# A change to a kernel

A Trainium2 kernel in Tile. Each change is traced through the code before it is run; then its result is given, and at the end why.

## The inputs

From the reference program:

~~~python
D_MODEL = 1024
BATCH = 1
SEQ = 2048
DEPTH = 1
DEC_BATCH = 1
DEC_SEQ = 1024
PAST_LEN = 128
MIX_WIDTH = D_MODEL
FOURIER_WIDTH = MIX_WIDTH // 2
FOURIER_GROUP_DIM = 128
FOURIER_GROUPS = FOURIER_WIDTH // FOURIER_GROUP_DIM
SGU_WIDTH = MIX_WIDTH - FOURIER_WIDTH
SGU_HEAD_DIM = 128
SGU_HEADS = SGU_WIDTH // SGU_HEAD_DIM
CHUNK = 128
IN_COLS = FOURIER_WIDTH + 2 * SGU_WIDTH
D_FF = 2816
CONV_WIDTH = 3
EPS = 1e-6
kernel_name = "fnet_gmlp_hybrid_encoder"
_drawn_inputs = setup_inputs
def setup_inputs(seed: int = 0) -> dict:
    key = jax.random.key(seed)
    ks = jax.random.split(key, 16)
    f32 = jnp.float32
    nrm = lambda k, shp, sc: jax.random.normal(k, shp, f32) * sc
    gain = lambda k, shp: 1.0 + 0.05 * jax.random.normal(k, shp, f32)
    return {
        "x_prompt": jax.random.normal(ks[0], (BATCH, SEQ, D_MODEL), f32),
        "x_sample": jax.random.normal(ks[1], (DEC_BATCH, DEC_SEQ, D_MODEL), f32),
        "pre_mix_norm": gain(ks[2], (DEPTH, D_MODEL)),
        "w_in": nrm(ks[3], (DEPTH, D_MODEL, IN_COLS), D_MODEL ** -0.5),
        "sgu_norm": gain(ks[4], (DEPTH, SGU_HEADS, SGU_HEAD_DIM)),
        "w_spatial": nrm(ks[5], (DEPTH, SGU_HEADS, CHUNK, CHUNK), CHUNK ** -0.5),
        "b_spatial": nrm(ks[6], (DEPTH, SGU_HEADS, CHUNK), 0.02),
        "w_out": nrm(ks[7], (DEPTH, MIX_WIDTH, D_MODEL), MIX_WIDTH ** -0.5),
        "post_mix_norm": gain(ks[8], (DEPTH, D_MODEL)),
        "pre_ffn_norm": gain(ks[9], (DEPTH, D_MODEL)),
        "w_up": nrm(ks[10], (DEPTH, D_MODEL, 2 * D_FF), D_MODEL ** -0.5),
        "conv_w": nrm(ks[11], (DEPTH, CONV_WIDTH, 2 * D_FF), CONV_WIDTH ** -0.5),
        "conv_b": nrm(ks[12], (DEPTH, 2 * D_FF), 0.02),
        "w_down": nrm(ks[13], (DEPTH, D_FF, D_MODEL), D_FF ** -0.5),
        "post_ffn_norm": gain(ks[14], (DEPTH, D_MODEL)),
    }
def setup_inputs(seed=0):
    import zlib
    import numpy as np
    out = dict(_drawn_inputs(seed))
    spreads = {}
    factors = {'b_spatial': 4.877, 'conv_b': 3.523}
    for name, (base, spread) in spreads.items():
        noise = np.random.default_rng([zlib.crc32(name.encode()), seed]).standard_normal(out[name].shape)
        drawn = base * np.exp(spread * noise) if base else spread * noise
        out[name] = __import__('jax').numpy.asarray(drawn.astype(out[name].dtype))
    for name, factor in factors.items():
        out[name] = (out[name] * factor).astype(out[name].dtype)
    return out
~~~

## The kernel

This version passes the check below. Parts that the changes do not touch are left out, as marked.

~~~python
import math
from collections import defaultdict
from contextlib import ExitStack
import numpy as np
import concourse.bass as bass
import concourse.tile as tile
from concourse import mybir
from concourse._compat import with_exitstack
F32 = mybir.dt.float32
F32R = mybir.dt.float32r
I32 = mybir.dt.int32
AF = mybir.ActivationFunctionType
ALU = mybir.AluOpType
D = 1024
FF = 2816
NFT = FF // 128
EPS = 1e-6
NT = 3072
SEQS = (2048, 1024)
TOK0 = (0, 2048)
def _tiles(b, par, kt):
    if b == 0:
        return 4 * par + kt, 8 + 4 * par + kt
    return 16 + 4 * par + kt, 16 + 4 * par + 2 + kt
# ... lines 25 to 31 left out
):
    nc = tc.nc
    U = ctx.enter_context(tc.tile_pool(name="u", bufs=43))
    H = ctx.enter_context(tc.tile_pool(name="h", bufs=14))
    C = ctx.enter_context(tc.tile_pool(name="c", bufs=1))
    S = ctx.enter_context(tc.tile_pool(name="s", bufs=3))
    def unit(name, dt=F32, shape=(128, 1024)):
        return U.tile(list(shape), dt, tag="u", name=name)
    def half(name, dt=F32, shape=(128, 512)):
        return H.tile(list(shape), dt, tag="h", name=name)
    consts = []
    def const(name, src, shape):
        t = C.tile(list(shape), F32, name=name, tag=name)
        consts.append((t, src))
        return t
    def const_load():
        for t, src in consts:
            nc.sync.dma_start(t, src)
        consts.clear()
    z_d = tc.dram_tile([24, 128, 512], F32, name="z_d")
    gT_d = tc.dram_tile([128, 4, NT], F32, name="gT_d")
    x1_d = tc.dram_tile([24, 128, D], F32, name="x1_d")
    xo_d = tc.dram_tile([3, 7, 128, 4, 512], F32, name="xo_d")
    wo_d = tc.dram_tile([4, NFT // 2, 128, 512], F32, name="wo_d")
    g_d = tc.dram_tile([128, NFT, NT], F32, name="g_d")
    c_d = tc.dram_tile([24, 128, 2, 512], F32, name="c_d")
    ws_d = tc.dram_tile([NFT, 4, 128, 512], F32, name="ws_d")
    gpre = const("gpre", g_pre, [128, 8])
    idt = const("idt", ident, [128, 128])
    jt = const("jt", jrev, [128, 128])
    gpf = const("gpf", g_pf, [128, 8])
    bsp = const("bsp", b_sp, [128, 4])
    cwt = const("cwt", cw, [128, 2 * NFT, 3])
    cbt = const("cbt", cb, [128, 2 * NFT])
    vec = nc.vector
    power = C.tile([128, 8], F32, name="power")
    nc.gpsimd.memset(power, -0.5)
    class Rsqrt:
        def __init__(self, ss, k, n, name, out=None):
            v = S.tile([128, k], F32, tag=f"nv{k}", name=f"{name}_v")
            self.y = S.tile([128, k], F32, tag=f"ny{k}", name=f"{name}_y") if out is None else out
            nc.gpsimd.tensor_scalar(v, ss, 1.0 / n, EPS, op0=ALU.mult, op1=ALU.add)
            nc.gpsimd.tensor_tensor(self.y, v, power[:, :k], op=ALU.pow)
        def col(self, i):
            return self.y[:, i : i + 1]
    def split(src, h, l, eng=None):
        nc.scalar.copy(h, src)
        (eng or vec).tensor_tensor(l, src, h.bitcast(F32), op=ALU.subtract)
    def split_scaled(src, col, h, l):
        nc.scalar.mul(h, src, col)
        vec.scalar_tensor_tensor(l, src, col, h.bitcast(F32), op0=ALU.mult, op1=ALU.subtract)
    PS = ctx.enter_context(tc.tile_pool(name="ps", bufs=8, space=bass.MemoryType.PSUM))
    def bank(name):
        return PS.tile([128, 512], F32, tag="b", name=name)
    events = defaultdict(list)
    LOAD, PREP, MM, OUT, STORE = range(5)
    def at(slot, order, fn, *args):
        events[slot].append((order, len(events[slot]), fn, args))
    B11, B21, T4, T2, T3, T1, B22 = range(7)
    def right_sums(t1, b11, b12, b21, b22, last=True):
        nc.gpsimd.tensor_tensor(t1, b12, b11, op=ALU.subtract)
        nc.gpsimd.tensor_tensor(b12, b22, b12, op=ALU.subtract)
        nc.gpsimd.tensor_tensor(b11, b12, b11, op=ALU.add)
        if last:
            nc.gpsimd.tensor_tensor(b21, b11, b21, op=ALU.subtract)
    class Stage:
        def __init__(self, name, n, srcs):
            self.name, self.n, self.srcs = name, n, srcs
            self.raw, self.op = {}, [None] * 7
        def load(self, j, parts=(0, 2)):
            for a in parts:
                m = min(2, self.n - a)
                if m > 0:
                    r = unit(f"sr{self.name}{j}{a}", F32, (128, 2, 512))
                    self.srcs(j, a, m, r)
                    self.raw.setdefault(j, []).extend(r[:, i] for i in range(m))
        def prep(self, j, ks=range(4)):
            for k in ks:
                if k >= self.n:
                    return
                r = self.raw[j][k]
                t = unit(f"so{self.name}{j}{k}", F32R, (128, 2, 512))
                nc.scalar.copy(t[:, 0], r)
                eng = vec if k % 2 == 0 or self.name[0] == 'w' or self.name == 'x0' and j in (B11, T2) else nc.gpsimd
                eng.tensor_tensor(t[:, 1], r, t[:, 0].bitcast(F32), op=ALU.subtract)
                self.raw[j][k] = None
                self.op[j] = (self.op[j] or []) + [t]
    class Step:
        POOL = ()
        ORDER = tuple(range(7))
        LEAD = 2
        CHAIN = ()
        def __init__(self, stage, nm):
            self.stage, self.nm, self.n = stage, nm, stage.n
            self.w, self.p = {}, {}
        def load(self):
            self.raw = [unit(f"ra{i}{self.nm}", F32, (128, 8, 128))[:, : 2 * self.n] for i in range(2)]
            self.fetch()
        def sums(self):
            n = self.n
            a11, a12 = self.raw[0][:, :n], self.raw[0][:, n:]
            a21, a22 = self.raw[1][:, :n], self.raw[1][:, n:]
            s1, s2, s3, s4 = (half(f"s{i}{self.nm}", F32, (128, 4, 128))[:, :n] for i in range(4))
            nc.gpsimd.tensor_tensor(s1, a21, a22, op=ALU.add)
            nc.gpsimd.tensor_tensor(s2, s1, a11, op=ALU.subtract)
            nc.gpsimd.tensor_tensor(s3, a11, a21, op=ALU.subtract)
            nc.gpsimd.tensor_tensor(s4, a12, s2, op=ALU.subtract)
            self.left = [a11, a12, a22, s2, s3, s1, s4]
        def prep(self, j):
            if j < 3:
                n = self.n
                src = (self.raw[0][:, :n], self.raw[0][:, n:], self.raw[1][:, n:])[j]
            else:
                src = self.left[j]
            t = unit(f"w{j}{self.nm}", F32R, (128, 2, 4, 128))[:, :, : self.n]
            split(src, t[:, 0], t[:, 1], nc.gpsimd if j in self.POOL else None)
            self.w[j] = t
        def mm(self, j):
            chained = j in self.CHAIN[1:]
            ps = self.p[j] = self.p[self.CHAIN[0]] if chained else bank(f"p{j}{self.nm}")
            w, op, n = self.w.pop(j), self.stage.op[j], self.n
            for k in range(n):
                for a, b in ((0, 0), (0, 1), (1, 0)):
                    nc.tensor.matmul(
                        ps, lhsT=w[:, a, k], rhs=op[k][:, b], start=k == 0 and a + b == 0 and not chained,
                        stop=k == n - 1 and a == 1, skip_group_check=j in self.CHAIN,
                    )
        def post(self, j):
            p, nm = self.p, self.nm
            if j == 0:
                self.u = half(f"u{nm}")
                nc.scalar.copy(self.u, p[0])
            elif j == 1:
                self.c11 = half(f"c11{nm}")
                vec.tensor_add(self.c11, self.u, p[1])
            elif j == 3:
                vec.tensor_add(self.u, self.u, p[3])
            elif j == 4:
                self.c21 = half(f"c21{nm}")
                vec.tensor_add(self.c21, self.u, p[4])
            elif j == 5:
                self.c22 = half(f"c22{nm}")
                vec.tensor_add(self.c22, self.c21, p[5])
                vec.tensor_sub(self.c21, self.c21, p[2])
                vec.tensor_add(self.u, self.u, p[5])
            elif j == 6:
                vec.tensor_add(self.u, self.u, p[6])
                self.c12 = self.u
        def quads(self, i):
            return (self.c21, self.c22) if i else (self.c11, self.c12)
    def place(s, step, which=None):
        step.s0, step.by = (s, 1) if which is None else (s + which, 2)
    def pos(step, k):
        return step.s0 + min(k, 0) + step.by * min(max(k, 0), 6) + max(k - 6, 0)
    def steps(step, ahead=2):
        at(pos(step, -6), LOAD, step.load)
        at(pos(step, -ahead), PREP - 0.2, step.sums)
        products(step)
    def products(step):
        for i, j in enumerate(step.ORDER):
            at(pos(step, i) - step.LEAD, PREP, step.prep, j)
            at(pos(step, i), MM, step.mm, j)
            at(pos(step, i), OUT, step.post, j)
    def turnover(s, stage, order=tuple(range(7)), lead=6, span=10):
        for n in range(28):
            j, k = order[n // 4], n % 4
            d = s - lead + n * span // 28
            if k % 2 == 0:
                at(d - 3, LOAD, stage.load, j, (k,))
            at(d, PREP + 0.1, stage.prep, j, (k,))
    rd = const("rd", rdft, [128, 128])
    gsg = half("gsg")
    wsp = unit("wsp", F32R, (128, 2, 4, 128))
    wsh, wsl = wsp[:, 0], wsp[:, 1]
    rall = C.tile([128, 24], F32, name="rall")
# ... lines 207 to 209 left out
    def wft_load(q):
        wft.append(unit(f"wft{q}", F32, (128, 4, 256)))
        nc.sync.dma_start(wft[q], wfT[:, :, q * 256 : q * 256 + 256])
    def ws_load():
        raws["ws"] = half("wsr", F32, (128, 4, 128))
        nc.sync.dma_start(raws["ws"], wsT)
        nc.sync.dma_start(gsg, g_sgu)
    def ws_split():
        split(raws.pop("ws"), wsh, wsl)
# ... lines 219 to 234 left out
    def wf_store():
        for e in range(2):
            for i in range(4):
                nc.sync.dma_start(wf_d[e, i], wf[e][i].bitcast(F32).rearrange("p k n -> p (k n)"))
    def wf_reload(i):
        for e in range(2):
            wf[e][i] = unit(f"wg{e}{i}", F32R, (128, 2, 512))
            nc.sync.dma_start(wf[e][i].bitcast(F32).rearrange("p k n -> p (k n)"), wf_d[e, i])
    stats = {}
    class Stat:
        def __init__(self, pr):
            self.pr, self.xc = pr, []
            stats[pr] = self
        def load(self):
            for j in range(2):
                t = unit(f"xc{self.pr}{j}")
                nc.sync.dma_start(t, xc[2 * self.pr + j])
                self.xc.append(t)
        def scale(self):
            pr = self.pr
            ss = S.tile([128, 2], F32, tag="ss1", name=f"ss1_{pr}")
            for j in range(2):
                nc.scalar.activation(self.xc[j], self.xc[j], AF.Square, accum_out=ss[:, j : j + 1])
            self.ss = ss
        def root(self):
            pr = self.pr
            self.r = Rsqrt(self.ss, 2, D, f"r1_{pr}", out=rall[:, 2 * pr : 2 * pr + 2])
    class Fourier:
        def __init__(self, n):
            self.n = n
        def load(self):
            self.xr = unit(f"xT{self.n}")
            nc.sync.dma_start(self.xr, xT[self.n])
        def prep(self):
            self.h, self.l = unit(f"xh{self.n}", F32R), unit(f"xl{self.n}", F32R)
            split(self.xr, self.h, self.l)
        def mm(self, ks=range(8)):
            if ks[0] == 0:
                self.pz = bank(f"pz{self.n}")
            for k in ks:
                xs = slice(k * 128, (k + 1) * 128)
                for a, e in ((self.h, 0), (self.h, 1), (self.l, 0)):
                    nc.tensor.matmul(
                        self.pz, lhsT=a[:, xs], rhs=wf[e][k // 2][:, k % 2],
                        start=k == 0 and a is self.h and e == 0, stop=k == 7 and a is self.l,
                    )
        def out(self):
            self.zt = half(f"z{self.n}")
            vec.tensor_scalar(self.zt, self.pz, stats[self.n // 2].r.col(self.n % 2), None, op0=ALU.mult)
        def store(self):
            nc.sync.dma_start(z_d[self.n], self.zt)
    class Heads(Stage):
        def load(self, q):
            a, b = q % 2, q // 2
            ts = [unit(f"wr{q}{i}", F32, (128, 2, 512)) for i in range(2)]
            for i, t in enumerate(ts):
                k = 4 * a + 2 * i
                nc.sync.dma_start(t, wuv[k : k + 2, :, 1 - b].rearrange("k p n -> p k n"))
            raws["uv", q] = ts
        def scale(self, q):
            for k in range(4):
                t = raws["uv", q][k // 2][:, k % 2]
                vec.tensor_scalar(t, t, gpre[:, 4 * (q % 2) + k : 4 * (q % 2) + k + 1], None, op0=ALU.mult)
        def sums(self, i):
            b11, b21, b12, b22 = (raws["uv", q][i] for q in range(4))
            t1 = unit(f"wt1{i}", F32, (128, 2, 512))
            right_sums(t1, b11, b12, b21, b22)
            for j, t in ((T4, b21), (T2, b11), (T3, b12), (T1, t1), (B22, b22)):
                self.raw.setdefault(j, []).extend([t[:, 0], t[:, 1]])
        def prep_first(self, j):
            q = (B11, B21).index(j)
            self.raw[j] = [t[:, e] for t in raws["uv", q] for e in range(2)]
            self.prep(j)
    class Gate(Step):
        def __init__(self, stage, pr):
            super().__init__(stage, f"g{pr}")
            self.pr = pr
        def fetch(self):
            for i in range(2):
                nc.sync.dma_start(self.raw[i].rearrange("p k n -> p (k n)"), xT[2 * self.pr + i])
# ... lines 315 to 333 left out
        def gelu(self, t, j):
            nc.scalar.activation(t[:, j], t[:, j], AF.Gelu_apprx_tanh, scale=stats[self.pr].r.col(j))
        def vout(self, j):
            if j == 0:
                self.vs = S.tile([128, 8], F32, tag="vs", name=f"vs{self.nm}")
# ... lines 339 to 345 left out
        def uout(self, j):
            self.gelu(self.u2, j)
        def vscale(self):
            self.rv = Rsqrt(self.vs, 8, 128, f"rv{self.nm}")
        def vnorm(self, j):
            v2 = self.v2
            for hd in range(4):
                cs = slice(hd * 128, (hd + 1) * 128)
                vec.scalar_tensor_tensor(
                    v2[:, j, cs], v2[:, j, cs], self.rv.col(4 * j + hd), gsg[:, cs], op0=ALU.mult, op1=ALU.mult
                )
        def vsplit(self):
            self.vh = unit(f"vh{self.nm}", F32R, (128, 2, 512))
            self.vl = unit(f"vl{self.nm}", F32R, (128, 2, 512))
            split(self.v2, self.vh, self.vl)
# ... lines 361 to 398 left out
        def turned(self):
            self.gT = unit(f"gT{self.nm}", F32, (128, 4, 2, 128))
            for j in range(2):
                off = 64 * ((1 - j) if self.mir else j)
                vec.tensor_copy(
                    self.gT[:, :, :, off : off + 64],
                    self.pt[j].rearrange("p (h e c) -> p h e c", h=4, e=2),
                )
# ... lines 407 to 420 left out
    NB = 12
    SB, SA = NB, NB + 7 * 12
# ... lines 423 to 446 left out
    def fourier_events(s, f):
        if s > 1:
            at(s - 2, LOAD if s > 2 else MM + 0.1, f.load)
        if s > 0:
            if s > 1:
                at(s - 1, PREP, f.prep)
            at(s, MM, f.mm)
        at(s, OUT, f.out)
        at(s + 3, STORE, f.store)
    at(0, MM, begin)
    for n in range(24):
        fourier_events(n if n < NB else SA + n - NB, fourier[n])
    for pr in range(12):
        if 0 < 2 * pr < NB:
            at(2 * pr - 2, LOAD if pr > 1 else MM + 0.1, stats[pr].load)
            at(2 * pr - 1, PREP + 0.3, stats[pr].scale)
            at(2 * pr - 1, OUT + 0.5, stats[pr].root)
    at(10, STORE, wf_store)
    for q, s in enumerate((1, 2, 3, 4)):
        at(s, LOAD + 0.5, heads.load, q)
        at(s + 2, PREP + 0.5, heads.scale, q)
    at(4, PREP + 0.6, heads.prep_first, B11)
    at(5, OUT + 0.6, heads.prep_first, B21)
    at(7, PREP + 0.5, heads.sums, 0)
    at(8, PREP + 0.5, heads.sums, 1)
    for j, s in ((T4, 9), (T2, 10), (T3, 11), (T1, 12), (B22, 13)):
        at(s, PREP + 0.6, heads.prep, j)
    at(7, LOAD + 0.5, ws_load)
    at(9, PREP + 0.5, ws_split)
    for i in range(4):
        at(SA - 6 + i, LOAD, wf_reload, i)
    for pr in range(12):
        s = SB + 7 * pr
# ... lines 480 to 482 left out
        if 2 * pr >= NB:
            at(s - 5, LOAD, stats[pr].load)
            at(s - 3, OUT + 0.5, stats[pr].scale)
            at(s - 2, OUT + 0.5, stats[pr].root)
# ... lines 487 to 497 left out
        at(s + 15, OUT + 0.5, g.turned)
        at(s + 16, STORE, g.gstore)
    gpm = None
    pmt = C.tile([128, 2], F32R, name="pmt")
    WP, WQ, WG, W4 = [], [], [], []
    def pm_load():
        nonlocal gpm
        gpm = unit("gpm")
        nc.sync.dma_start(gpm, g_pm)
        pmr = S.tile([128, 2], F32, tag="pmr", bufs=1, name="pmr")
        nc.sync.dma_start(pmr, pm)
        vec.tensor_copy(pmt, pmr)
    def wg_load(i):
        raws["g", i] = unit(f"wgr{i}")
        nc.sync.dma_start(raws["g", i], wg[i])
    def wg_split(i):
        h, l = unit(f"wgh{i}", F32R), unit(f"wgl{i}", F32R)
        split(raws.pop(("g", i)), h, l)
        WG.append((h, l, 128))
    def wf_load(key, i, s1, s2):
        n = s1.shape[0]
        a, b = unit(f"w{key}a{i}"), unit(f"w{key}b{i}")
        nc.sync.dma_start(a[:n], s1)
        nc.sync.dma_start(b[:n], s2)
        raws[key, i] = (a, b, n)
    def wf_split(key, i, op, to):
        a, b, n = raws.pop((key, i))
        nc.gpsimd.tensor_tensor(a[:n], a[:n], b[:n], op=op)
        h, l = unit(f"w{key}h{i}", F32R), unit(f"w{key}l{i}", F32R)
        split(a[:n], h[:n], l[:n])
        to.append((h, l, n))
    def w4_load():
        a, b = unit("w4a"), unit("w4b")
        for q in range(3):
            nc.sync.dma_start(a[32 * q : 32 * q + 32], w14)
            nc.sync.dma_start(b[32 * q : 32 * q + 32], w24)
        raws["4"] = (a, b)
    def w4_split():
        a, b = raws.pop("4")
        nc.gpsimd.tensor_tensor(a[:96], a[:96], b[:96], op=ALU.add)
        h = unit("w4h", F32R)
        nc.scalar.copy(h[:96], a[:96])
        vec.tensor_sub(h[64:96], a[64:96], h[64:96].bitcast(F32))
        W4.append(h)
    def product(o0, o1, aparts, wparts, first=True, last=True, chain=False):
        n_last = len(aparts) - 1
        for i, ((ah, al), (w_h, w_l, n)) in enumerate(zip(aparts, wparts)):
            for a, w, st, sp in (
                (ah, w_h, first and i == 0, False), (ah, w_l, False, False), (al, w_h, False, last and i == n_last)
            ):
                for c, o in ((0, o0), (1, o1)):
# ... lines 549 to 551 left out
    OFFS = (0, 128, 260, 384)
    p4z = [C.tile([128, 96], F32, name=f"p4z{i}") for i in range(2)]
    for t in p4z:
        vec.memset(t, 0.0)
    GROUPS = [(0, 3), (6, 4), (14, 4)]
    KPAIRS = [(k0 + i, k0 + n + i) for k0, n in GROUPS for i in range(n)]
    def wd_load(i):
        ka, kb = KPAIRS[i]
        bs = [half(f"wd{i}{q}") for q in range(4)]
        for q in range(4):
            c = (q % 2) * 512
            nc.sync.dma_start(bs[q], wd[(ka, kb)[q // 2], :, c : c + 512])
        raws["wd", i] = bs
    def wd_sums(i, n):
# ... lines 566 to 572 left out
        )[n]
        nc.gpsimd.tensor_tensor(out, x, y, op=op)
    def wd_store(i):
        b11, b12, b21, _, t1 = raws.pop(("wd", i))
        for q, t in enumerate((t1, b11, b12, b21)):
            nc.sync.dma_start(wo_d[q, i], t)
    class Side:
        def __init__(self, b, par):
            self.b, self.par, self.n = b, par, SEQS[b] // 256
            self.zz, self.hl = {}, {}
        def load(self, st):
            zz = unit(f"zz{self.b}{self.par}{st}", F32, (128, 2, 512))
            c0 = (0, 16)[self.b] + st
            nc.sync.dma_start(zz[:, 0], z_d[c0])
            nc.sync.dma_start(zz[:, 1], z_d[c0 + self.n])
            self.zz[st] = zz
        def prep(self, sts):
            for st in sts:
                zz = self.zz[st]
                vec.tensor_tensor(zz[:, 0], zz[:, 0], zz[:, 1], op=(ALU.add, ALU.subtract)[self.par])
            for st in sts:
                hl = unit(f"ehl{self.b}{self.par}{st}", F32R, (128, 2, 512))
                split(self.zz.pop(st)[:, 0], hl[:, 0], hl[:, 1])
                self.hl[st] = (hl[:, 0], hl[:, 1])
    class Mix:
        def __init__(self, i, side, kt):
            self.i, self.side, self.kt = i, side, kt
            self.b, self.par, self.n = side.b, side.par, side.n
            self.nm = f"{self.b}{self.par}{kt}"
            self.tiles = _tiles(self.b, self.par, kt)
            self.special = self.par == 0 and kt == 0
            self.raw, self.th, self.tl = {}, {}, {}
            self.g, self.xr, self.e, self.t1 = {}, {}, {}, {}
        def tload(self, cs):
            t = unit(f"tr{self.nm}{cs}", F32, (128, 8, 128))[:, : self.n]
            nc.sync.dma_start(t, (tab0, tab1)[self.b][cs, self.par, self.kt])
            self.raw[cs] = t
        def tprep(self, cs):
            self.th[cs] = unit(f"th{self.nm}{cs}", F32R, (128, 8, 128))[:, : self.n]
            self.tl[cs] = unit(f"tl{self.nm}{cs}", F32R, (128, 8, 128))[:, : self.n]
            split(self.raw.pop(cs), self.th[cs], self.tl[cs])
# ... lines 614 to 625 left out
        def dft_out(self):
            self.pqs = half(f"pqs{self.nm}")
            nc.scalar.copy(self.pqs, self.pq)
            self.p4 = p4z[self.i % 2]
            vec.tensor_copy(
                self.p4.rearrange("p (q c) -> p q c", q=3)[:, :, 0:4],
                self.pq[:, 256:260].unsqueeze(1).broadcast_to([128, 3, 4]),
            )
        def turn(self):
            self.pT, self.pT4 = bank(f"pT{self.nm}"), bank(f"pT4{self.nm}")
            for q, o in enumerate(OFFS):
                nc.tensor.transpose(self.pT[:, q * 128 : (q + 1) * 128], self.pqs[:, o : o + 128], idt)
            nc.tensor.transpose(self.pT4[:96, 0:128], self.p4, idt)
        def turned(self):
# ... lines 640 to 642 left out
            q4 = S.tile([96, 128], F32R, tag="q4", bufs=2, name=f"q4{self.nm}")
# ... lines 644 to 648 left out
        def even(self):
            self.x = [bank(f"x{c}{self.nm}") for c in range(2)]
            product(*self.x, self.P, WP, last=False)
            for c in range(2):
                nc.tensor.matmul(
                    self.x[c], lhsT=self.q4, rhs=W4[0][:96, c * 512 : (c + 1) * 512], start=False, stop=True
                )
        def even_out(self):
            self.es = unit(f"es{self.nm}", F32, (128, 2, 512))
            for c in range(2):
                nc.scalar.copy(self.es[:, c], self.x[c])
        def odd(self):
            self.o = [bank(f"o{c}{self.nm}") for c in range(2)]
            product(*self.o, self.Q, WQ, chain=True)
# ... lines 663 to 670 left out
        def centre(self):
            psp = self.psp = bank(f"psp{self.nm}")
            for st in range(self.n):
                for e in range(2):
                    nc.tensor.matmul(
                        psp[:2, 0:260], lhsT=pmt, rhs=self.side.hl[st][e][:, 0:260],
                        start=st == 0 and e == 0, stop=st == self.n - 1 and e == 1,
                    )
        def centre_out(self):
            sc = 1.0 / math.sqrt(SEQS[self.b])
            row = self.row = S.tile([2, 352], F32, tag="row", bufs=1, name=f"row{self.nm}")
            nc.gpsimd.memset(row, 0.0)
            nc.scalar.mul(row[:, 0:256], self.psp[:2, 0:256], sc)
            for q in range(3):
                nc.scalar.mul(row[:, 256 + 32 * q : 260 + 32 * q], self.psp[:2, 256:260], sc)
        def centre_turn(self):
            pst = self.pst = bank(f"pst{self.nm}")
            for q, (o, w) in enumerate(((0, 128), (128, 128), (256, 96))):
                nc.tensor.transpose(pst[:w, 2 * q : 2 * q + 2], self.row[:, o : o + w], idt[:2, :2])
        def centre_turned(self):
            nm, pst = self.nm, self.pst
            h = S.tile([128, 4], F32R, tag="sph", bufs=1, name=f"sph{nm}")
            l = S.tile([128, 4], F32R, tag="spl", bufs=1, name=f"spl{nm}")
            q4 = S.tile([96, 2], F32R, tag="sq4", bufs=1, name=f"sq4{nm}")
# ... lines 695 to 698 left out
        def centre_mm(self):
            h, l, q4 = self.sp
            self.mid = [bank(f"mid{c}{self.nm}") for c in range(2)]
            mid = [m[:2] for m in self.mid]
            product(*mid, [(h[:, 2 * q : 2 * q + 2], l[:, 2 * q : 2 * q + 2]) for q in range(2)], WP, last=False)
            for c in range(2):
                nc.tensor.matmul(mid[c], lhsT=q4, rhs=W4[0][:96, c * 512 : (c + 1) * 512], start=False, stop=True)
        def load(self):
            for i in range(2):
                t = self.tiles[i]
                gr = half(f"gr{self.nm}{i}", F32, (128, 4, 128))
                nc.sync.dma_start(gr, gT_d[:, :, t * 128 : (t + 1) * 128])
                self.g[i] = gr
        def xload(self):
            for i in range(2):
                xr = unit(f"xr{self.nm}{i}")
                nc.sync.dma_start(xr, x_po[self.tiles[i]])
                self.xr[i] = xr
        def gprep(self, i):
            gh = half(f"gh{self.nm}{i}", F32R, (128, 4, 128))
            gl = half(f"gl{self.nm}{i}", F32R, (128, 4, 128))
            split(self.g[i], gh, gl)
            self.g[i] = [(gh[:, h], gl[:, h]) for h in range(4)]
        def direct(self):
            product(*self.o, self.g[0], WG, first=False, chain=True)
        def direct_out(self):
            for c in range(2):
                vec.tensor_add(self.ds[:, c], self.ds[:, c], self.o[c])
        def mirrored(self):
            self.m = [bank(f"m{c}{self.nm}") for c in range(2)]
            product(*self.m, self.g[1], WG)
        def mirrored_out(self):
            for c in range(2):
                vec.tensor_add(self.es[:, c], self.es[:, c], self.m[c])
        def norm(self):
            nm = self.nm
            ss = S.tile([128, 2], F32, tag="ss2", name=f"ss2{nm}")
# ... lines 736 to 740 left out
            self.ss2 = ss
        def rs2(self):
            self.r2 = Rsqrt(self.ss2, 2, D, f"r2{self.nm}")
        def residual(self):
            for i in (1, 0):
                m = self.x1[i]
                vec.scalar_tensor_tensor(m, m, self.r2.col(i), gpm, op0=ALU.mult, op1=ALU.mult)
                nc.gpsimd.tensor_tensor(m, m, self.xr[i], op=ALU.add)
        def squares(self):
            ss3 = self.ss3 = S.tile([128, 2], F32, tag="ss3", name=f"ss3{self.nm}")
            for i in (1, 0):
                nc.scalar.activation(self.xr[i], self.x1[i], AF.Square, accum_out=ss3[:, i : i + 1])
        def rs3(self):
            self.r3 = Rsqrt(self.ss3, 2, D, f"r3{self.nm}")
        def norm2(self):
            for i in (1, 0):
                nc.scalar.mul(self.xr[i], self.x1[i], self.r3.col(i))
        def xagain(self, i):
            self.xr[i] = unit(f"xa{self.nm}{i}")
            nc.sync.dma_start(self.xr[i], x1_d[self.tiles[i]])
        def squares_again(self, i):
            ss3 = self.ss3 = S.tile([128, 2], F32, tag="ss3", name=f"ss3{self.nm}{i}")
            for c in range(2):
                sq = half(f"sqa{self.nm}{i}{c}")
                nc.scalar.activation(
                    sq, self.xr[i][:, c * 512 : c * 512 + 512], AF.Square, accum_out=ss3[:, c : c + 1]
                )
        def rs_again(self, i):
            vec.tensor_add(self.ss3[:, 0:1], self.ss3[:, 0:1], self.ss3[:, 1:2])
            self.r3 = Rsqrt(self.ss3[:, 0:1], 1, D, f"r3{self.nm}{i}")
        def norm_again(self, i):
            nc.scalar.mul(self.xr[i], self.xr[i], self.r3.col(0))
        def x1store(self):
            for j in range(2):
                nc.sync.dma_start(x1_d[self.tiles[j]], self.x1[j])
# ... lines 776 to 790 left out
        def place(self, j, op):
            t = self.tiles[j]
            return xo_d[t // 8, op, :, :, (t % 4) * 128 : (t % 4) * 128 + 128]
        def hstore(self, j):
            if self.par == 0:
                nc.sync.dma_start(self.place(j, B11), self.xr[j][:, 0:4])
                nc.sync.dma_start(self.place(j, B21), self.xr[j][:, 4:8])
            else:
                nc.sync.dma_start(self.place(j, B22), self.xr[j][:, 4:8])
        def eload(self, j):
            e = unit(f"he{self.nm}{j}", F32, (128, 8, 128))
            nc.sync.dma_start(e[:, 0:4], self.place(j, B11))
            nc.sync.dma_start(e[:, 4:8], self.place(j, B21))
            self.e[j] = e
        def sums(self, j):
            t1 = half(f"t1{self.nm}{j}", F32, (128, 4, 128))
            e, o = self.e[j], self.xr[j]
            right_sums(t1, e[:, 0:4], o[:, 0:4], e[:, 4:8], o[:, 4:8], False)
            self.t1[j] = t1
        def sums_last(self, j):
            e = self.e[j]
            vec.tensor_sub(e[:, 4:8], e[:, 0:4], e[:, 4:8])
        def tstore(self, j):
            e, o = self.e[j], self.xr[j]
            for op, src in ((T1, self.t1[j]), (T3, o[:, 0:4]), (T2, e[:, 0:4]), (T4, e[:, 4:8])):
                nc.sync.dma_start(self.place(j, op), src)
    B1 = SA + 24 - NB + 2
    sides = {(b, par): Side(b, par) for b in range(2) for par in range(2)}
    mixes = []
    for (b, par), side in sides.items():
        s0 = B1 + 4 * len(mixes)
        for kt in range(SEQS[b] // 512):
            mixes.append(Mix(len(mixes), side, kt))
        parts = [[st for st in range(side.n) if 3 * st // side.n == k] for k in range(3)]
        for k, sts in enumerate(parts):
            for st in sts:
                at(s0 - 6 + k, LOAD, side.load, st)
            at(s0 - 5 + k, PREP - 0.5, side.prep, sts)
    w14 = w1p[256:288]
    w24 = w2p[256:288]
    at(B1 - 10, LOAD, pm_load)
    for i in range(2):
        at(B1 - 8 + i, LOAD, wf_load, "p", i, w1p[i * 128 : i * 128 + 128], w2p[i * 128 : i * 128 + 128])
        at(B1 - 8 + i, PREP, wf_split, "p", i, ALU.add, WP)
        at(B1 - 8 + i, LOAD, wf_load, "q", i, w2q[i * 128 : i * 128 + 128], w1q[i * 128 : i * 128 + 128])
        at(B1 - 8 + i, PREP, wf_split, "q", i, ALU.subtract, WQ)
    at(B1 - 8, LOAD, w4_load)
    at(B1 - 4, PREP, w4_split)
    for i in range(4):
        at(B1 - 3 + i // 2, LOAD, wg_load, i)
        at(B1, PREP, wg_split, i)
    def together(*fns):
        for f in fns:
            f()
    LATE = B1 + 83
    for i, m in enumerate(mixes):
        s = B1 + 4 * i
        for cs in range(2):
            at(s - 6 + cs, LOAD, m.tload, cs)
            at(s - 4 + cs, PREP, m.tprep, cs)
        at(s - 2, MM, m.dft)
        at(s - 2, OUT, m.dft_out)
        at(s - 1, MM, m.turn)
        at(s - 1, OUT, m.turned)
        at(s - 3, LOAD, m.load)
        at(s - 1, OUT - 0.5, m.gprep, 1)
        at(s, MM, m.even)
        at(s, OUT, m.even_out)
        if m.special:
            at(s - 2, MM, m.centre)
            at(s - 2, OUT, m.centre_out)
            at(s - 1, MM, m.centre_turn)
            at(s - 1, OUT, m.centre_turned)
            at(s, MM, m.centre_mm)
        at(s + 1, LOAD, m.xload)
        at(s + 1, PREP, m.mirrored)
        at(s + 1, PREP - 0.5, m.odd)
        at(s + 1, OUT, m.odd_out)
        at(s + 1, PREP, m.gprep, 0)
        at(s + 2, OUT + 0.5, m.mirrored_out)
        at(s + 3, MM - 0.5, m.direct)
        at(s + 3, MM, m.direct_out)
        at(s + 3 + 4 * (i == 11), OUT + 0.7, m.norm)
        at(s + 4 + 6 * (i == 11), PREP - 0.1, m.rs2)
        at(s + 4 + 6 * (i == 11), OUT + 0.5, m.residual)
        at(s + 7 + 6 * (i == 11), STORE, m.x1store)
        if i < 10:
            at(s + 5, OUT + 0.5, m.squares)
            at(s + 6, PREP - 0.1, m.rs3)
            at(s + 6, OUT + 0.6, m.norm2)
            t = (s + 7, s + 7)
        else:
            t = (LATE + 56 * (i - 10), LATE + 28 + 56 * (i - 10))
            for j in range(2):
                at(t[j] - 9, LOAD, m.xagain, j)
                at(t[j] - 6, OUT + 0.5, m.squares_again, j)
                at(t[j] - 5, OUT + 0.5, m.rs_again, j)
                at(t[j] - 2, PREP, m.norm_again, j)
        for j in range(2):
            at(t[j], OUT + 0.5, m.hturn, j)
            at(t[j] + 2, STORE, m.hstore, j)
            if m.par == 1:
                at(t[j] + (2 if i < 10 else 7), LOAD, m.eload, j)
                at(t[j] + (3 + j if i < 10 else 8), OUT + 0.8, m.sums, j)
                at(t[j] + (5 + j if i < 10 else 10), PREP + 0.8, m.sums_last, j)
                at(t[j] + (6 + j if i < 10 else 11), STORE, m.tstore, j)
    halo = C.tile([128, 2 * NFT], F32, name="halo")
    part = C.tile([128, 2 * NFT], F32, name="part")
    fix = C.tile([128, 2 * NFT], F32, name="fix")
    class Up(Step):
        POOL = (4,)
        ORDER = (B11, T2, T3, T1, T4, B22, B21)
        def __init__(self, stage, blk, ft):
            super().__init__(stage, f"u{blk}_{ft}")
            self.blk, self.ft, self.t, self.src = blk, ft, {}, {}
            self.LEAD = 3 if blk else 2
            if blk:
                self.POOL = (T3, T4, B21)
        def fetch(self):
            for i in range(2):
                nc.sync.dma_start(self.raw[i].rearrange("p k n -> p (k n)"), w_up[i * NFT + self.ft])
        def sstore(self):
            for j in range(3, 7):
                nc.sync.dma_start(ws_d[self.ft, j - 3], self.left[j].rearrange("p k n -> p (k n)"))
        def load_left(self, j):
            t = self.src[j] = half(f"a{j}{self.nm}", F32, (128, 4, 128))
            c = 512 * (j > 0)
            src = w_up[(j == 2) * NFT + self.ft, :, c : c + 512] if j < 3 else ws_d[self.ft, j - 3]
            nc.sync.dma_start(t.rearrange("p k n -> p (k n)"), src)
        def prep(self, j):
            if self.blk == 0:
                return super().prep(j)
            t = unit(f"w{j}{self.nm}", F32R, (128, 2, 4, 128))
            split(self.src.pop(j), t[:, 0], t[:, 1], nc.gpsimd if j in self.POOL else None)
            self.w[j] = t
        def post(self, j):
            p = self.p
            if j == B11:
                self.u = half(f"u{self.nm}")
                nc.scalar.copy(self.u, p[j])
            elif j == T2:
                self.v = half(f"v{self.nm}")
                vec.tensor_add(self.v, self.u, p[j])
            elif j == T3:
                self.r = half(f"r{self.nm}")
                vec.tensor_add(self.r, self.v, p[j])
            elif j == T1:
                self.c22 = p[j]
                vec.tensor_add(self.v, self.v, p[j])
                vec.tensor_add(p[j], self.r, p[j])
            elif j == T4:
                self.c21 = p[j]
                vec.tensor_sub(p[j], self.r, p[j])
# ... lines 944 to 949 left out
        def centre(self, gu):
            ti = gu * NFT + self.ft
            t = self.t[gu] = unit(f"t{gu}{self.nm}", F32, (128, 2, 512))
            for i, p in enumerate(self.quads(gu)):
                nc.scalar.activation(t[:, i], p, AF.Identity, bias=cbt[:, ti : ti + 1], scale=cwt[:, ti, 1:2])
                if self.blk == 0 and i == 1:
                    nc.scalar.copy(halo[:, ti : ti + 1], p[:, 511:512])
        def taps(self, gu, which):
            blk, ti = self.blk, gu * NFT + self.ft
            e, o = self.quads(gu)
            te, to = self.t[gu][:, 0], self.t[gu][:, 1]
            w0, w2 = cwt[:, ti, 0:1], cwt[:, ti, 2:3]
            one = slice(ti, ti + 1)
            def add(d, a, w):
                vec.scalar_tensor_tensor(d, a, w, d, op0=ALU.mult, op1=ALU.add)
            if blk == 0 and which == 0:
                add(te, o, w2)
                add(te[:, 1:512], o[:, 0:511], w0)
            elif blk == 0:
                add(to, e, w0)
                add(to[:, 0:511], e[:, 1:512], w2)
                vec.tensor_copy(part[:, one], to[:, 511:512])
            elif blk == 1 and which == 0:
                add(te[:, 1:512], o[:, 1:512], w0)
                add(te[:, 1:512], o[:, 0:511], w2)
                add(te[:, 0:1], o[:, 511:512], w2)
                add(te[:, 0:1], halo[:, one], w0)
            elif blk == 1:
                add(to[:, 1:512], e[:, 1:512], w2)
                add(to[:, 0:511], e[:, 1:512], w0)
                add(to[:, 511:512], e[:, 0:1], w0)
                vec.scalar_tensor_tensor(
                    fix[:, one], e[:, 0:1], w2, part[:, one], op0=ALU.mult, op1=ALU.add
                )
            elif which == 0:
                add(te[:, 0:256], o[:, 0:256], w2)
                add(te[:, 1:257], o[:, 0:256], w0)
                add(te[:, 257:512], o[:, 257:512], w0)
                add(te[:, 257:512], o[:, 256:511], w2)
                add(te[:, 256:257], o[:, 511:512], w2)
            else:
                add(to[:, 0:256], e[:, 0:256], w0)
                add(to[:, 0:256], e[:, 1:257], w2)
                add(to[:, 257:512], e[:, 257:512], w2)
                add(to[:, 256:511], e[:, 257:512], w0)
                add(to[:, 511:512], e[:, 256:257], w0)
        def gate(self):
            ga = self.t[0]
            nc.scalar.activation(ga, ga, AF.Gelu_apprx_tanh)
            nc.gpsimd.tensor_tensor(ga, ga, self.t[1], op=ALU.mult)
        def store(self):
            c0 = self.blk * 1024
            nc.sync.dma_start(g_d[:, self.ft, c0 : c0 + 1024], self.t[0].rearrange("p c n -> p (c n)"))
    def last_token():
        nc.scalar.activation(fix[:, 0:NFT], fix[:, 0:NFT], AF.Gelu_apprx_tanh)
        vec.tensor_mul(fix[:, 0:NFT], fix[:, 0:NFT], fix[:, NFT : 2 * NFT])
    def last_token_store():
        nc.sync.dma_start(g_d[:, :, 1023], fix[:, 0:NFT])
    s = B1 + 4 * len(mixes)
    for blk in range(3):
        def x_src(j, a, m, dst, blk=blk):
            nc.sync.dma_start(dst[:, :m], xo_d[blk, j, :, a : a + m])
        stage = Stage(f"x{blk}", 4, x_src)
        if blk == 1:
            for i in range(NFT // 2):
                d = s + 10 + 12 * i
                at(d, LOAD, wd_load, i)
                for n in range(4):
                    at(d + 3 + 2 * n, PREP, wd_sums, i, n)
                at(d + 11, STORE, wd_store, i)
        if blk:
            turnover(s, stage, Up.ORDER, 12, 22)
        else:
            for i, j in enumerate(Up.ORDER):
                d = s + max(2 * i - 3, -2)
                at(d - 1 - (i > 0), LOAD, stage.load, j)
                at(d, PREP - 0.3, stage.prep, j)
        for ft in range(NFT):
            u = Up(stage, blk, ft)
            pair = ft < 2 or ft > NFT - 3
            place(s - 7 * (ft % 2) if pair else s, u, ft % 2 if pair else None)
            first = blk == 0 and ft < 2
            if first:
                u.POOL = ()
                at(u.s0 - 2, LOAD, u.load)
                at(u.s0 - 2, PREP - 0.2, u.sums)
                products(u)
            elif blk == 0:
                steps(u, 3)
            else:
                for i, j in enumerate(u.ORDER):
                    at(pos(u, i) - 6, LOAD, u.load_left, j)
                products(u)
            if blk == 0:
                at(u.s0 + (4 if pair else 2), STORE, u.sstore)
            at(pos(u, 4), OUT + 0.1, u.centre, 1)
            at(pos(u, 4) + 1, OUT + 0.2, u.taps, 1, 0)
            at(pos(u, 4) + 2, OUT + 0.2, u.taps, 1, 1)
            at(pos(u, 6), OUT + 0.1, u.centre, 0)
            at(pos(u, 7), OUT + 0.2, u.taps, 0, 0)
            at(pos(u, 8), OUT + 0.6, u.taps, 0, 1)
            at(pos(u, 10), OUT + 0.3, u.gate)
            at(pos(u, 12), STORE, u.store)
            s += 7
        if blk == 1:
            at(s + 5, OUT + 0.5, last_token)
            at(s + 6, STORE, last_token_store)
    gpo = None
    def po_load():
        nonlocal gpo
        gpo = unit("gpo")
        nc.sync.dma_start(gpo, g_po)
    class Down(Step):
        ORDER = (B11, B21, T2, T1, T3, B22, T4)
        CHAIN = (B11, T2, T3, T4)
        def __init__(self, stage, q, tp):
            super().__init__(stage, f"d{q}_{tp}")
            self.q, self.tp = q, tp
            self.k0 = GROUPS[q][0]
            self.closing = q == 2 and tp > 9
        def fetch(self):
            for i in range(2):
                t = 2 * self.tp + i
                nc.sync.dma_start(
                    self.raw[i], g_d[:, self.k0 : self.k0 + 2 * self.n, t * 128 : (t + 1) * 128]
                )
        def cstore(self):
            for i in range(2):
                for h in range(2):
                    nc.sync.dma_start(c_d[2 * self.tp + i, :, h], self.c[i][h])
        def cload(self):
            self.c = []
            for i in range(2):
                c = unit(f"c{i}{self.nm}", F32, (128, 2, 512))
                nc.sync.dma_start(c, c_d[2 * self.tp + i])
                self.c.append(c)
        def post(self, j):
            p, add = self.p, vec.tensor_add
            new = {B11: 0, T2: 1, T3: 3, T4: 2}.get(j)
            if j == B11 and self.q == 0:
                self.c = [[None, None], [None, None]]
            if self.q == 0 and new is not None:
                self.c[new // 2][new % 2] = half(f"c{new}{self.nm}")
                nc.scalar.copy(self.c[new // 2][new % 2], p[j])
            (c11, c12), (c21, c22) = self.c if self.q == 0 else ((c[:, 0], c[:, 1]) for c in self.c)
            if self.q or new is None:
                c = {B11: c11, B21: c11, T2: c12, T1: c12, B22: c12, T3: c22, T4: c21}[j]
                add(c, c, p[j])
            if j == T3:
                add(c22, c22, p[T1])
        def cstore2(self, i):
            nc.sync.dma_start(c_d[2 * self.tp + i], self.c[i])
        def squares(self):
            ss = self.ss = S.tile([128, 2], F32, tag="ss4", name=f"ss4{self.nm}")
            self.x1 = [unit(f"x1{i}{self.nm}", F32, (128, 2, 512)) for i in range(2)]
            for i in (1, 0):
                nc.scalar.activation(self.x1[i], self.c[i], AF.Square, accum_out=ss[:, i : i + 1])
        def xload(self):
            for i in (1, 0):
                nc.sync.dma_start(self.x1[i].rearrange("p c n -> p (c n)"), x1_d[2 * self.tp + i])
        def scale(self):
            self.r = Rsqrt(self.ss, 2, D, f"r4{self.nm}")
        def closing_load(self):
            self.sq = [half(f"sq{i}{self.nm}") for i in range(2)]
            self.x1 = [unit(f"x1{i}{self.nm}", F32, (128, 2, 512)) for i in range(2)]
            self.ss = S.tile([128, 4], F32, tag="ssl", bufs=1, name="ssl")
            self.xload()
        def square(self, i, h):
            c, one = self.c[i][:, h], slice(2 * h + i, 2 * h + i + 1)
            nc.scalar.activation(self.sq[h], c, AF.Square, accum_out=self.ss[:, one])
            nc.gpsimd.tensor_tensor(c, c, gpo[:, h * 512 : h * 512 + 512], op=ALU.mult)
        def closing_out(self):
            ss = self.ss[:, 0:2]
            vec.tensor_add(ss, ss, self.ss[:, 2:4])
            r = Rsqrt(ss, 2, D, "rl")
            c = self.c[1][:, 0]
            nc.scalar.mul(c, c, r.col(1))
            nc.gpsimd.tensor_tensor(c, c, self.x1[1][:, 0], op=ALU.add)
            for i, h in ((0, 0), (1, 1), (0, 1)):
                c = self.c[i][:, h]
                vec.scalar_tensor_tensor(c, c, r.col(i), self.x1[i][:, h], op0=ALU.mult, op1=ALU.add)
            for i, h in ((0, 0), (1, 1), (1, 0), (0, 1)):
                nc.sync.dma_start(y[2 * self.tp + i, :, h * 512 : h * 512 + 512], self.c[i][:, h])
        def yout(self, i):
            cf = self.c[i].rearrange("p c n -> p (c n)")
            vec.scalar_tensor_tensor(cf, cf, self.r.col(i), gpo, op0=ALU.mult, op1=ALU.mult)
            nc.gpsimd.tensor_tensor(self.c[i], self.c[i], self.x1[i], op=ALU.add)
        def ystore(self, i):
            nc.sync.dma_start(y[2 * self.tp + i], self.c[i].rearrange("p c n -> p (c n)"))
    for q in range(3):
        def w_src(j, a, m, dst, q=q):
            k0, n = GROUPS[q]
            kk = KPAIRS.index((k0, k0 + n)) + a
            if j in (B11, B21, B22):
                k = k0 + a + (0 if j == B11 else n)
                c = 512 if j == B22 else 0
                src = wd[k : k + m, :, c : c + 512]
            else:
                src = wo_d[(T1, T2, T3, T4).index(j), kk : kk + m]
            nc.sync.dma_start(dst[:, :m], src.rearrange("k p n -> p k n"))
        stage = Stage(f"w{q}", GROUPS[q][1], w_src)
        turnover(s, stage, Down.ORDER, *((14, 18), (16, 20), (7, 11))[q])
        if q == 2:
            at(s - 2, LOAD, po_load)
        for tp in range(12):
            d = Down(stage, q, tp)
            place(s, d)
            steps(d, 3)
            if q == 0:
                at(s + 8, STORE, d.cstore)
                s += 7
                continue
            at(s - 2, LOAD, d.cload)
            if q == 1:
                at(s + 8, STORE, d.cstore2, 0)
                at(s + 8, STORE, d.cstore2, 1)
            elif tp == 11:
                at(s + 1, LOAD, d.closing_load)
                at(s + 2, OUT + 0.1, d.square, 0, 0)
                at(s + 4, OUT + 0.1, d.square, 1, 1)
                at(s + 5, OUT + 0.1, d.square, 0, 1)
                at(s + 6, OUT + 0.1, d.square, 1, 0)
                at(s + 6, OUT + 0.2, d.closing_out)
            else:
                e = 3 if d.closing else 0
                at(s + 10 - e, MM, d.squares)
                at(s + 11 - e, LOAD, d.xload)
                at(s + 11 - e, PREP + 0.5, d.scale)
                at(s + 12 - e, PREP + 0.5, d.yout, 1)
                at(s + 14 - e, OUT + 0.3, d.yout, 0)
                at(s + 14 - e, STORE, d.ystore, 1)
                at(s + 15 - e, STORE, d.ystore, 0)
            s += 7
    with tc.manual_schedule():
        for slot in sorted(events):
            for _, _, fn, args in sorted(events[slot], key=lambda e: e[:2]):
                fn(*args)
def _po(s):
    q = s // 4
    m = np.arange(q)
    em = s - 2 * m
    em[0] = s // 2
    ed, od, om = 2 * m, 2 * m + 1, s - 1 - 2 * m
    return [ed, od, em, om] if s == 2048 else [ed, em, od, om]
_PO = np.concatenate([np.concatenate(_po(2048)), 2048 + np.concatenate(_po(1024))])
_SLOT = np.concatenate([np.arange(0, 128, 2), np.arange(1, 128, 2)])
def _tables(s):
    st = s // 256
    pos = (128 * np.arange(st)[:, None] + _SLOT[None, :]).reshape(-1)
    out = np.empty((2, 2, s // 512, 128, st, 128), np.float32)
    for par in range(2):
        for kt in range(s // 512):
            k1 = 2 * (128 * kt + np.arange(128)) + par
            ang = 2 * np.pi * ((pos[:, None] * k1[None, :]) % s) / s
            for cs, f in enumerate((np.cos, np.sin)):
                v = f(ang) / np.sqrt(s)
                out[cs, par, kt] = v.reshape(st, 128, 128).transpose(1, 0, 2)
    return out
def _constants():
    c = np.arange(128)
    ang = 2 * np.pi * ((c[:, None] * c[None, :]) % 128) / 128
    r = np.concatenate([np.cos(ang)[:, :65], np.sin(ang)[:, 1:64]], 1) / np.sqrt(128)
    j = np.zeros((128, 128), np.float32)
    j[np.arange(64), 63 - np.arange(64)] = 1
    j[64 + np.arange(64), 127 - np.arange(64)] = 1
    pm = np.where(np.arange(128) < 64, 1.0, -1.0).astype(np.float32)
    return {
        "rdft": r.astype(np.float32),
        "tab0": _tables(2048),
# ... lines 1219 to 1223 left out
def _layout(i):
# ... lines 1225 to 1235 left out
    def qrows(w):
        w = w.reshape(252, D)
        return np.concatenate([w[:128], pad(4), w[128:]])
    a = {
# ... lines 1240 to 1254 left out
        "g_pf": cols(i["pre_ffn_norm"][0]),
        "w_up": w_up.reshape(8, 128, 2 * NFT, 128).transpose(2, 1, 0, 3).reshape(2 * NFT, 128, D),
        "cw": i["conv_w"][0].reshape(3, 2 * NFT, 128).transpose(2, 1, 0),
        "cb": cols(i["conv_b"][0]),
        "wd": w_down.reshape(NFT, 128, D),
        "g_po": rep(i["post_ffn_norm"][0]),
    }
    return a
_NAMES = [
# ... lines 1264 to 1267 left out
def kernel(**inputs):
# ... lines 1269 to 1273 left out
    args = [
        nc.dram_tensor(n, arrays[n].shape, mybir.dt.from_np(arrays[n].dtype), kind="ExternalInput").ap()
        for n in _NAMES
    ]
    y = nc.dram_tensor("y", (24, 128, D), F32, kind="ExternalOutput").ap()
# ... lines 1279 to 1286 left out
~~~

## The check

Each version is built for the chip and then run in the instruction-level simulator with its race detector on. The run must end, and the outputs must be finite and agree with the reference within bounds. A version can fail by a data race, a semaphore race, a deadlock, NaN or inf, wrong values, a read of memory that it has not written, or a refusal by the build. The simulator fills memory that was never written with NaN and refuses most reads of bytes that still belong to an earlier tile. Tile gives a tile its slot at its first write; tiles of one tag take their slots in the order in which the code first writes them, while other ready work may be reordered; a deadlock over slots is found when the kernel is built.

## Change 1, to the kernel above

~~~diff
--- before.py
+++ after.py
@@ -112,7 +112,7 @@
                 r = self.raw[j][k]
                 t = unit(f"so{self.name}{j}{k}", F32R, (128, 2, 512))
                 nc.scalar.copy(t[:, 0], r)
-                eng = vec if k % 2 == 0 or self.name[0] == 'w' or self.name == 'x0' and j in (B11, T2) else nc.gpsimd
+                eng = vec if k % 2 == 0 or self.name in ('w1', 'w2') or self.name == 'x0' and j in (B11, T2) else nc.gpsimd
                 eng.tensor_tensor(t[:, 1], r, t[:, 0].bitcast(F32), op=ALU.subtract)
                 self.raw[j][k] = None
                 self.op[j] = (self.op[j] or []) + [t]
@@ -862,7 +862,8 @@
             at(s - 1, MM, m.centre_turn)
             at(s - 1, OUT, m.centre_turned)
             at(s, MM, m.centre_mm)
-        at(s + 1, LOAD, m.xload)
+        n = s + 3 if i < 11 else B1 + 64
+        at(s + 1 if i < 11 else n - 1, LOAD, m.xload)
         at(s + 1, PREP, m.mirrored)
         at(s + 1, PREP - 0.5, m.odd)
         at(s + 1, OUT, m.odd_out)
@@ -870,10 +871,10 @@
         at(s + 2, OUT + 0.5, m.mirrored_out)
         at(s + 3, MM - 0.5, m.direct)
         at(s + 3, MM, m.direct_out)
-        at(s + 3 + 4 * (i == 11), OUT + 0.7, m.norm)
-        at(s + 4 + 6 * (i == 11), PREP - 0.1, m.rs2)
-        at(s + 4 + 6 * (i == 11), OUT + 0.5, m.residual)
-        at(s + 7 + 6 * (i == 11), STORE, m.x1store)
+        at(n, OUT + 0.7, m.norm)
+        at(n + 1, PREP - 0.1, m.rs2)
+        at(n + 1, OUT + 0.5, m.residual)
+        at(n + 4, STORE, m.x1store)
         if i < 10:
             at(s + 5, OUT + 0.5, m.squares)
             at(s + 6, PREP - 0.1, m.rs3)
@@ -1026,7 +1027,7 @@
                 at(d, PREP - 0.3, stage.prep, j)
         for ft in range(NFT):
             u = Up(stage, blk, ft)
-            pair = ft < 2 or ft > NFT - 3
+            pair = ft < 2 or ft > NFT - 3 and blk < 2
             place(s - 7 * (ft % 2) if pair else s, u, ft % 2 if pair else None)
             first = blk == 0 and ft < 2
             if first:
@@ -1148,7 +1149,7 @@
                 src = wo_d[(T1, T2, T3, T4).index(j), kk : kk + m]
             nc.sync.dma_start(dst[:, :m], src.rearrange("k p n -> p k n"))
         stage = Stage(f"w{q}", GROUPS[q][1], w_src)
-        turnover(s, stage, Down.ORDER, *((14, 18), (16, 20), (7, 11))[q])
+        turnover(s, stage, Down.ORDER, *((7, 12), (16, 20), (7, 11))[q])
         if q == 2:
             at(s - 2, LOAD, po_load)
         for tp in range(12):
~~~

### Trace

1. Hunks in order.
 (a) `Stage.prep`: the engine test `self.name[0] == 'w'` becomes `self.name in ('w1', 'w2')`. Odd-k subtractions of stage `w0` move from Vector to GpSimd; tiles are tag `u`.
 (b) Mix loop: `n = s + 3 if i < 11 else B1 + 64`; `xload` of mix 11 moves to n - 1.
 (c) `norm`, `rs2`, `residual` and `x1store` are keyed to n. This touches `es`, `ds`, `xr`, `gpm`, `ss2` and `x1_d`.
 (d) `pair` no longer holds for the last two fts of blk 2.
 (e) `turnover` for q = 0 gets lead 7, span 12 instead of 14, 18. Tag `u`.

2. Hunk (a): does GpSimd get a legal operand? `eng.tensor_tensor(t[:, 1], r, t[:, 0].bitcast(F32), ...)` has `r` from `unit("sr...")` and `t` from `unit("so...")`, both SBUF. The Trainium skill's PSUM page forbids GpSimd only PSUM operands, so this closes. `w0` has n = 3 (`GROUPS[0] = (0, 3)`), so only k = 1 moves. The name given to `Heads` is left out; if it begins with `w`, its odd k also moves, with the same operands and arithmetic.

3. Numbers for (b): SB = 12, SA = 96, B1 = 96 + 24 - 12 + 2 = 110. For i < 11, n = s + 3 gives xload s + 1, norm s + 3, rs2 and residual s + 4, x1store s + 7, as before. For i = 11, s = 154: xload goes from 155 to 173, norm from 161 to 174, rs2 and residual from 164 to 175, x1store from 167 to 178.

4. Does anything read mix 11's result too early? `LATE = B1 + 83 = 193`, so t = (249, 277) and `xagain` runs at 240 and 268, reading `x1_d` after the store at 178. Down's `xload` is later still. `squares` and `norm2` are guarded by `i < 10`. `self.xr` is filled at 173 before `residual` at 175 reads it. The body of `norm` is partly left out; its visible inputs `es` and `ds` are finished at 156 and 157. The name `n` is evaluated inside `at(...)`, and `turnover`, `wf_load`, `w_src` and `product` bind their own, so no late binding is upset.

5. Does delaying mix 11 overflow tag `u` (43 slots)? Kept longer: `es`, `ds` to 178 and `gpm` to 175. Up blk 0 starts at 158: ft 0 has s0 = 158 and ft 1 has 159 (step 2), ft 2 has 172, ft 3 has 179. Stage `x0` is prepared at 156, 157, 159, 161, 163, 165, 167, so 28 tiles stand from 167.
 Slot 165: 24 operands, 4 raw, 3 `ra`, 3 `w`, 3 held = 37.
 Slot 167: 28 operands, 2 raw going out, 2 old `ra`, 2 `ra` of ft 2, 3 `w`, 2 `t`, 3 held = 42.
 Slot 170: 28 + 2 + 3 + 3 + 3 = 39.

6. Slot 173 is the tight one. Before it: 28 operands, 2 `ra` (ft 2), 2 `w`, 4 `t` (ft 0 gates at 174, ft 1 at 175), 3 held = 39. LOAD adds 2 `xr`, then 2 `ra` of ft 3, giving 43. PREP then asks for ft 2's T1 weight: 44 in text order, one too many. Is that a cycle? The slot comes back when `mm` of T2 at 173 has finished reading its `w`. That matmul needs its weight (prepped at 171), its operands (prepped earlier) and a PSUM bank. ft 0's last taps are at 172, and ft 2's B11 bank was copied to `u` in 172's OUT, so banks are available through earlier instructions. The tensor queue does not wait for the stalled scalar copy. The stall is short rather than circular, provided the builder lets the matmul pass.

7. Slot 174 repeats it: T4's weight waits for T3's matmul, whose own inputs predate the wait. T4's split frees `raw[1]`, and ft 0's gate frees `t[1]`, leaving about 41 at `norm`; two fresh tiles there, if any, would still fit. At 175 `residual` frees `xr` and `gpm`. At 176: 28 + 1 + 2 + 3 + 3 + 2 = 39. The sync queue is not blocked on a slot, since all four LOAD tiles fit in 43.

8. Small pools: `ss2` and the `nv2`/`ny2` tags have 3 slots, and mix 11 is the last mix user; the next two-column Rsqrt users lie in Down. No conflict.

9. Hunk (d): with `pair` false, ft 20 and 21 of blk 2 take `place(s, u, None)`, so s0 = S - 14 and S - 7, where S is the start of Down. This is the rhythm of ft 2 to 19, with `load_left` at pos - 6 and LEAD 3. The last gate is at S + 3 and its store at S + 5. Down first loads blk 2 tokens at tp = 8, around S + 50, so `g_d` is written first.

10. Hunk (e): do new operands fit while old ones live? Old operands fall four per slot from S - 7. New preps sit at S - 7 + 3n//7: group offsets 0, 1, 3, 5, 6, 8, 10, three tiles each, with raw loads three slots before.
 At S - 7: 28 old, 4 `w`, 2 `t`, 5 raw, 3 new = 42.
 At S - 6: 24 + 4 new + 4 raw + 4 `w` + 2 `t` = 38, plus 2 `ra` of Down = 40. After that it falls.

11. Are new operands ready for Down tp 0, which uses group i at S + i? The last k = 2 preps are n = 4i + 2: i = 0 at S - 7, i = 3 at S - 1, i = 5 at S + 2, i = 6 at S + 4. Each precedes its `mm` in text, so `self.stage.op[j]` is complete. The `wo_d` pieces were stored in blk 1.

12. PSUM at the crossing: ft 21's last taps read at S + 1, while Down chains four products in one bank and takes four banks per tile, against Up's seven. Halves: the last `load_left` tile is consumed at S - 4, before Down's four `s` tiles at S - 3. Both fit the pools of 8 and 14.

13. Weighing: no wrong order, uninitialised read or illegal operand appears. The riskiest access is ft 2's T1 weight at slot 173, one tile over 43 in text order; the T2 matmuls of the same slot, the last readers of their weight, release its slot without depending on the waiting copy. A slot deadlock there is the remaining risk; the forecast is a pass.

Verdict before the run: it passes the check (chance of passing: 75 in 100).

### Result

The version passed the check. It also gave the right result on a Trainium2 chip.

## Why change 1 passed

A near version deadlocked:

~~~text
DeadlockException: Deadlock detected!
Tile w5u0_2_7339 (needed by I-7340, InstTensorCopy from kernel.py::78) is waiting for a slot of tag 'u' of pool 'u' (bufs=43); all of that tag's slots are held by em110_6628, em111_6837, es110_6568, es111_6782, gpm_3383, ra0u0_2_7146, ra0u0_3_7331, ra1u0_2_7147, ra1u0_3_7332, sox000_6848, sox001_6851, sox002_6854, sox003_6857, sox010_7171, sox011_7174, sox012_7177, sox013_7180, sox020_7060, sox021_7063, sox022_7066, sox023_7069, sox030_6881, sox031_6884, sox032_6887, sox033_6890, sox040_6952, sox041_6955, sox042_6958, sox043_6961, sox050_7004, sox051_7007, sox052_7010, sox053_7013, sox060_7116 [cut]
[cut]
~~~

From that version to this one:

~~~diff
--- before.py
+++ after.py
@@ -863,6 +863,6 @@
             at(s - 1, OUT, m.centre_turned)
             at(s, MM, m.centre_mm)
-        n = s + 3 if i < 10 else B1 + 62 + 6 * (i - 10)
-        at(s + 1 if i < 10 else n - 1, LOAD, m.xload)
+        n = s + 3 if i < 11 else B1 + 64
+        at(s + 1 if i < 11 else n - 1, LOAD, m.xload)
         at(s + 1, PREP, m.mirrored)
         at(s + 1, PREP - 0.5, m.odd)
@@ -1150,5 +1150,5 @@
             nc.sync.dma_start(dst[:, :m], src.rearrange("k p n -> p k n"))
         stage = Stage(f"w{q}", GROUPS[q][1], w_src)
-        turnover(s, stage, Down.ORDER, *((7, 13), (16, 20), (7, 11))[q])
+        turnover(s, stage, Down.ORDER, *((7, 12), (16, 20), (7, 11))[q])
         if q == 2:
             at(s - 2, LOAD, po_load)
~~~

The tightest place, which slot 174 repeats, is slot 173. `w5u0_2`, ft 2's T1 weight, is asked for there while 28 `x0` operands, mix 11's two sums, `gpm`, two `xr`, four `ra` and four `t` tiles are live: 41. The T2 and T3 weights make 43 and the request 44. Those two go without the waiting copy: `w, op, n = self.w.pop(j), ...` feeds matmuls whose weights were split at 171 and 172. That leaves 41 of 43.

The near version put mix 10 at n = 172 and mix 11 at 178. Its message shows `es110`, `em110`, `es111`, `em111` and `gpm` held: two tiles more. With mix 10's `xr` loaded at 171, the sum is 43 with both weights gone. The printed list shows 34 holders and is cut; three operands, four `t` and two `xr` likely complete it.

What would free a slot stands behind the request: ft 0's `gate` behind the Scalar copy, and `residual` behind the Vector subtraction of the same `split`. The Trainium skill calls both queues strict FIFO. The deciding slot rule comes from the code and the message. `if i < 11` lets mix 10 run its `norm` at s + 3 = 153 and its `x1store` at 157.

The trace in hindsight. Steps 6 and 7 decided it: they found slot 173, the very weight the near version names, and the text-order count of 44 recounts as 28 + 3 held + 2 `xr` + 4 `ra` + 4 `t` + 2 weights + 1. Step 6 rested on a guess about the builder, "provided the builder lets the matmul pass"; the pass settles that for this schedule. Step 2 rested on the unprinted name of `Heads`, and steps 4 and 7 on `norm`, partly left out; the passing run and chip result close those doubts. Step 10's 42 at S - 7 and 40 at S - 6 recount correctly; the near version's span of 13 alone was not run.

To carry over. When a change delays work that holds tiles of a crowded tag, count the tag at each first write, subtract only the tiles whose release does not queue behind the waiting instruction, and compare the rest plus the request with `bufs`.
